# A change to a kernel

A Trainium2 kernel in Tile. Each change is traced through the code before it is run; then its result is given, and at the end why.

## The inputs

From the reference program:

~~~python
D_MODEL = 1024
BATCH = 1
SEQ = 256
DEPTH = 1
HEAD_DIM = 64
SB_HEADS = 8
SB_WIDTH = SB_HEADS * HEAD_DIM
RWKV_HEADS = 8
RWKV_WIDTH = RWKV_HEADS * HEAD_DIM
DECAY_RANK = 64
ICLR_RANK = 64
GATE_RANK = 128
RWKV_COLS = 3 * RWKV_WIDTH + DECAY_RANK + ICLR_RANK + GATE_RANK
IN_COLS = 3 * SB_WIDTH + RWKV_COLS + 2 * D_MODEL
PLE_DIM = 256
N_EXPERTS = 32
TOP_K = 4
EXPERT_HIDDEN = D_MODEL
SWIGLU_LIMIT = 7.0
SWIGLU_ALPHA = 1.702
Q_BLOCK = 128
MOE_BLOCK = 256
RMS_EPS = 1e-5
GN_EPS = 64e-5
kernel_name = "hybrid_stickbreak_rwkv7_moe_block"
_drawn_inputs = setup_inputs
def setup_inputs(seed: int = 0) -> dict:
    key = jax.random.key(seed)
    ks = jax.random.split(key, 32)
    L, D, E, F = DEPTH, D_MODEL, N_EXPERTS, EXPERT_HIDDEN
    nrm = lambda k, shape, s: jax.random.normal(k, shape, jnp.float32) * s
    return {
        "x": nrm(ks[0], (BATCH, SEQ, D), 1.0),
        "p": nrm(ks[1], (L, BATCH, SEQ, PLE_DIM), 1.0),
        "mix_norm_g": 1.0 + nrm(ks[2], (L, D), 0.02),
        "w_in": nrm(ks[3], (L, D, IN_COLS), D ** -0.5),
        "rwkv_mu": jax.random.uniform(ks[4], (L, RWKV_COLS), jnp.float32),
        "rwkv_w0": jax.random.uniform(ks[5], (L, RWKV_WIDTH), jnp.float32, -4.0, 1.0),
        "rwkv_w_up": nrm(ks[6], (L, DECAY_RANK, RWKV_WIDTH), 0.5 * DECAY_RANK ** -0.5),
        "rwkv_a0": nrm(ks[7], (L, RWKV_WIDTH), 0.1),
        "rwkv_a_up": nrm(ks[8], (L, ICLR_RANK, RWKV_WIDTH), ICLR_RANK ** -0.5),
        "rwkv_g_up": nrm(ks[9], (L, GATE_RANK, RWKV_WIDTH), GATE_RANK ** -0.5),
        "rwkv_k_k": 0.85 + nrm(ks[10], (L, RWKV_WIDTH), 0.05),
        "rwkv_k_a": 1.0 + nrm(ks[11], (L, RWKV_WIDTH), 0.05),
        "rwkv_r_k": nrm(ks[12], (L, RWKV_HEADS, HEAD_DIM), 0.1),
        "rwkv_lnx_w": 1.0 + nrm(ks[13], (L, RWKV_WIDTH), 0.02),
        "rwkv_lnx_b": nrm(ks[14], (L, RWKV_WIDTH), 0.01),
        "w_out_a": nrm(ks[15], (L, SB_WIDTH, D), SB_WIDTH ** -0.5),
        "w_out_b": nrm(ks[16], (L, RWKV_WIDTH, D), RWKV_WIDTH ** -0.5),
        "w_out": nrm(ks[17], (L, D, D), D ** -0.5),
        "ffn_norm_g": 1.0 + nrm(ks[18], (L, D), 0.02),
        "router_w": nrm(ks[19], (L, D, E), D ** -0.5),
        "router_b": nrm(ks[20], (L, E), 0.01),
        "exp_w1": nrm(ks[21], (L, E, D, 2 * F), D ** -0.5),
        "exp_b1": nrm(ks[22], (L, E, 2 * F), 0.01),
        "exp_w2": nrm(ks[23], (L, E, F, D), F ** -0.5),
        "exp_b2": nrm(ks[24], (L, E, D), 0.01),
        "ple_norm_g": 1.0 + nrm(ks[25], (L, D), 0.02),
        "ple_gate_w": nrm(ks[26], (L, D, D), D ** -0.5),
        "ple_proj_w": nrm(ks[27], (L, PLE_DIM, D), PLE_DIM ** -0.5),
        "final_norm_g": 1.0 + nrm(ks[28], (D,), 0.02),
    }
def setup_inputs(seed=0):
    import zlib
    import numpy as np
    out = dict(_drawn_inputs(seed))
    spreads = {}
    factors = {'rwkv_lnx_w': 2.733,
     'rwkv_lnx_b': 8.764,
     'exp_b1': 8.0,
     'exp_b2': 8.0,
     'ple_norm_g': 47.72,
     'final_norm_g': 7.513}
    for name, (base, spread) in spreads.items():
        noise = np.random.default_rng([zlib.crc32(name.encode()), seed]).standard_normal(out[name].shape)
        drawn = base * np.exp(spread * noise) if base else spread * noise
        out[name] = __import__('jax').numpy.asarray(drawn.astype(out[name].dtype))
    for name, factor in factors.items():
        out[name] = (out[name] * factor).astype(out[name].dtype)
    return out
~~~

## The kernel

This version passes the check below. Parts that the changes do not touch are left out, as marked.

~~~python
import math
from contextlib import ExitStack
import concourse.bass as bass
import concourse.tile as tile
from concourse import mybir
from concourse.bass import ds
from concourse._compat import with_exitstack
F32 = mybir.dt.float32
F32R = mybir.dt.float32r
I32 = mybir.dt.int32
U32 = mybir.dt.uint32
AF = mybir.ActivationFunctionType
OP = mybir.AluOpType
AX = mybir.AxisListType
PSUM = bass.MemoryType.PSUM
P = 128
D = 1024
KT = 8
S = 256
TB = 2
NE = 32
TOPK = 4
CAP = 64
SBW = 512
GN_EPS = 64e-5
# ... lines 26 to 32 stand in the diff
    tc: tile.TileContext,
    x, p, mix_norm_g, w_in, rwkv_mu, rwkv_w0, rwkv_w_up, rwkv_a0, rwkv_a_up,
    rwkv_g_up, rwkv_k_k, rwkv_k_a, rwkv_r_k, rwkv_lnx_w, rwkv_lnx_b,
    w_out_a, w_out_b, w_out, ffn_norm_g, router_w, router_b,
    exp_w1, exp_b1, exp_w2, exp_b2, ple_norm_g, ple_gate_w, ple_proj_w,
    final_norm_g, out,
    dbg=None, stop=99,
):
    nc = tc.nc
    V, A, G, PE = nc.vector, nc.scalar, nc.gpsimd, nc.tensor
    if dbg is None:
        dbg = lambda name, ap_: None
    x = x[0]
    p = p[0, 0]
    w_in = w_in[0]
    out = out[0]
    cst = ctx.enter_context(tc.tile_pool(name="cst", bufs=1))
    stream = ctx.enter_context(tc.tile_pool(name="stream", bufs=2))
    small = ctx.enter_context(tc.tile_pool(name="small", bufs=2))
    def mm(o, l, r, start, stop):
        PE.matmul(o, l, r, start=start, stop=stop)
    pro = ExitStack()
    gpool = pro.enter_context(tc.tile_pool(name="gpool", bufs=1, side="right"))
    apB = pro.enter_context(tc.tile_pool(name="apB", bufs=1, side="right"))
    apool_cm = ExitStack()
    ap_ = apool_cm.enter_context(tc.tile_pool(name="apool", bufs=1))
    x_sb = ap_.tile([P, TB, D], F32, tag="AR", name="x_sb")
    xv = x.rearrange("(tb q) d -> q tb d", q=P)
    for tb in range(TB):
# ... lines 62 to 65 left out
    def put_rows(key, ap, n):
        COL[key] = row[0]
        (A if key == "mix" else G).dma_start(prow[row[0]:row[0] + n, :], ap.rearrange("(n q) -> n q", q=P))
        row[0] += n
    put_rows("mix", mix_norm_g[0], 8)
    put_rows("mu", rwkv_mu[0], 14)
    put_rows("w0", rwkv_w0[0], 4)
    put_rows("a0", rwkv_a0[0], 4)
    put_rows("kk", rwkv_k_k[0], 4)
    put_rows("ka", rwkv_k_a[0], 4)
    put_rows("rk", rwkv_r_k[0].rearrange("h n -> (h n)"), 4)
    put_rows("lw", rwkv_lnx_w[0], 4)
    put_rows("lb", rwkv_lnx_b[0], 4)
    put_rows("ple", ple_norm_g[0], 8)
    put_rows("ffn", ffn_norm_g[0], 8)
    NROW = row[0]
    assert NROW == 66
    def load_piece(src, shape, pool=None):
# ... lines 84 to 92 stand in the diff
                wl.rearrange("q (a b) -> q a b", b=shape[1]))
    w_in_v = w_in.rearrange("(kt q) c -> q kt c", q=P)
    d0 = ap_.tile([P, P], F32, tag="d0", name="d0")
    G.iota(d0, pattern=[[1, P]], base=0, channel_multiplier=-1,
           allow_small_or_imprecise_dtypes=True)
    ident = cst.tile([P, P], F32, name="ident")
    V.tensor_scalar(ident, d0, 0.0, None, op0=OP.is_equal)
    ones = cst.tile([P, P], F32, name="ones")
    V.memset(ones, 1.0)
    triu = cst.tile([P, P], F32, name="triu")
    V.tensor_scalar(triu, d0, 0.0, None, op0=OP.is_gt)
    iota64 = cst.tile([P, 2, CAP], F32, name="iota64")
    G.iota(iota64, pattern=[[0, 2], [1, CAP]], base=1, channel_multiplier=0,
           allow_small_or_imprecise_dtypes=True)
    iota32 = cst.tile([P, NE], F32, name="iota32")
    G.iota(iota32, pattern=[[1, NE]], base=0, channel_multiplier=0,
           allow_small_or_imprecise_dtypes=True)
    i2 = cst.tile([P, CAP], F32, name="i2")
    V.tensor_tensor(i2, ident[:, 0:64], ident[:, 64:128], op=OP.add)
# ... lines 112 to 114 left out
    V.tensor_copy(identr, ident)
    tri_ge = ap_.tile([P, P], F32, tag="tri_ge", name="tri_ge")
    V.tensor_scalar(tri_ge, d0, 0.0, None, op0=OP.is_le)
# ... lines 118 to 124 left out
    V.tensor_tensor(rowi, rowi, coli, op=OP.bitwise_xor)
# ... lines 126 to 128 left out
    V.tensor_scalar(blk, xg, 64.0, None, op0=OP.is_lt)
    ltm = ap_.tile([P, P], F32, tag="e6", name="ltm")
    V.tensor_scalar(ltm, d0, 0.0, None, op0=OP.is_lt)
    V.tensor_tensor(xg, xg, ltm, op=OP.mult)
# ... lines 133 to 135 left out
    for l in range(6):
        V.tensor_tensor(lvl[:, l, :], lvl[:, l, :], lvl[:, l + 1, :], op=OP.subtract)
    V.tensor_tensor(lvl, lvl, ident.unsqueeze(1).to_broadcast([P, 7, P]), op=OP.add)
# ... lines 139 to 142 left out
    V.tensor_scalar(hge, hsel, 0.0, None, op0=OP.is_ge)
    V.scalar_tensor_tensor(hsel, hsel, 64.0, hge, op0=OP.is_lt, op1=OP.mult)
    pps_cm = ExitStack()
    pps = pps_cm.enter_context(tc.tile_pool(name="pps", bufs=2, space=PSUM))
    def bank(tag, bufs):
        return pps.tile([P, 512], F32, tag=tag, name=tag, bufs=bufs)
    def rstd_of(ss, n, scale, eps, tag):
        ms = small.tile([P, n], F32, tag=tag + "m", name=tag + "m")
        V.tensor_scalar(ms, ss, scale, eps, op0=OP.mult, op1=OP.add)
        r = small.tile([P, n], F32, tag=tag + "r", name=tag + "r")
        G.tensor_tensor(r, ms, nhalf[:, 0:n], op=OP.pow)
        return r
    def norm_T(src, junk, gcols, hH, hL, tag):
        ss = small.tile([P, TB], F32, tag="nss", name="nss")
        for tb in range(TB):
            A.activation(junk[tb], src[:, tb, :], AF.Square, accum_out=ss[:, tb:tb + 1])
        rs = rstd_of(ss, TB, 1.0 / D, RMS_EPS, "n")
        for tb in range(TB):
            if tb == 0:
                V.tensor_scalar(junk[tb], src[:, tb, :], rs[:, tb:tb + 1], None, op0=OP.mult)
            else:
                A.activation(junk[tb], src[:, tb, :], AF.Copy, scale=rs[:, tb:tb + 1])
        for k2 in range(4):
            ps = bank(tag, 2)
            for i in range(2):
                for tb in range(TB):
                    kt = 2 * k2 + i
                    PE.transpose(ps[:, i * 256 + tb * 128:i * 256 + (tb + 1) * 128],
                                 junk[tb][:, kt * P:(kt + 1) * P], ident)
            for i in range(2):
                kt = 2 * k2 + i
                pv = ps[:, i * 256:(i + 1) * 256]
                A.activation(hH[:, kt, :], pv, AF.Copy, scale=gcols[:, kt:kt + 1])
                V.scalar_tensor_tensor(hL[:, kt, :], pv, gcols[:, kt:kt + 1], hH[:, kt, :].bitcast(F32),
                                       op0=OP.mult, op1=OP.subtract)
    pc = cst.tile([P, NROW], F32, name="pc")
    psp = bank("z", 2)
    PE.transpose(psp[:, 0:NROW], prow, ident[0:NROW, 0:NROW])
    V.tensor_copy(pc, psp[:, 0:NROW])
    def col(key, i=0, n=1):
        return pc[:, COL[key] + i:COL[key] + i + n]
    omu = ap_.tile([P, 14], F32, tag="omu", name="omu")
    V.tensor_scalar(omu, col("mu", 0, 14), -1.0, 1.0, op0=OP.mult, op1=OP.add)
    oka = ap_.tile([P, 4], F32, tag="oka", name="oka")
    V.tensor_scalar(oka, col("ka", 0, 4), -1.0, 1.0, op0=OP.mult, op1=OP.add)
    def z_T(w, ps):
        wh, wl = w
        for i in range(2):
            o = ps[:, i * 256:(i + 1) * 256]
            cs = slice(i * P, (i + 1) * P)
            for kt in range(KT):
                mm(o, wh[:, kt, cs], hTH[:, kt, :], kt == 0, False)
                mm(o, wh[:, kt, cs], hTL[:, kt, :], False, False)
                mm(o, wl[:, kt, cs], hTH[:, kt, :], False, kt == KT - 1)
                if kt % 4 == 3:
                    yield 0
    def z_tok(w, ps, lH, lL):
        wh, wl = w
        for tb in range(TB):
            o = ps[:, tb * 256:(tb + 1) * 256]
            ts_ = slice(tb * P, (tb + 1) * P)
            for kt in range(KT):
                mm(o, lH[:, kt, ts_], wh[:, kt, :], kt == 0, False)
                mm(o, lL[:, kt, ts_], wh[:, kt, :], False, False)
                mm(o, lH[:, kt, ts_], wl[:, kt, :], False, kt == KT - 1)
                if kt % 4 == 3:
                    yield 0
    def run(gen):
        for _ in gen:
            pass
    def e4(tag):
        return ap_.tile([P, 4, S], F32, tag=tag, name="t_" + tag)
    def flat(t):
        return t.rearrange("q a b -> q (a b)")
    def lerp(ps, dst, m):
        for i in range(2):
            mu = col("mu", m + i)
            pv = ps[:, i * 256:(i + 1) * 256]
            A.activation(dst[:, i, :], pv, AF.Copy, scale=omu[:, m + i:m + i + 1])
            V.scalar_tensor_tensor(dst[:, i, 1:S], pv[:, 0:S - 1], mu, dst[:, i, 1:S],
                                   op0=OP.mult, op1=OP.add)
# ... lines 224 to 230 left out
    def load_next():
        if pos[0] < len(plan):
# ... lines 233 to 240 left out
            st_q.append((load_piece(src, sh), sh))
    def split_next():
        if pos[1] < len(plan):
            pos[1] += 1
            st, sh = st_q.pop(0)
            wq.append(split_piece(st, sh))
            load_next()
    def next_w():
# ... lines 249 to 251 left out
        return wq.pop(0)
    for _ in range(2):
        load_next()
    dbg("@norm", None)
    hTH = ap_.tile([P, KT, S], F32R, tag="hTH", name="hTH")
    hTL = ap_.tile([P, KT, S], F32R, tag="hTL", name="hTL")
    junk = [ap_.tile([P, D], F32, tag=f"e{tb + 1}", name="junk") for tb in range(TB)]
# ... lines 259 to 265 left out
    lo = ap_.tile([P, 2, S], F32, tag="e8", name="lo")
    ps = bank("z", 2)
# ... lines 268 to 274 left out
        ps = bank("z", 2)
# ... lines 276 to 278 left out
    sg = e4("e4")
    a_t = e4("e5")
    g_t = e4("e6")
    for which in range(3):
        for c in range(2):
            ps = bank("r", 2)
            for i in range(2):
                j = 2 * c + i
                o = ps[:, i * 256:(i + 1) * 256]
                cs = slice(j * P, (j + 1) * P)
                if which == 0:
                    mm(o, wua[0:64, cs], lo[0:64, 0, :], True, True)
                elif which == 1:
                    mm(o, wua[64:128, cs], lo[64:128, 0, :], True, True)
                else:
                    mm(o, gup[:, cs], lo[:, 1, :], True, True)
            for i in range(2):
                j = 2 * c + i
                o = ps[:, i * 256:(i + 1) * 256]
                if which == 0:
                    A.activation(sg[:, j, :], o, AF.Sigmoid, bias=col("w0", j))
                elif which == 1:
                    A.activation(a_t[:, j, :], o, AF.Sigmoid, bias=col("a0", j))
            if which == 2:
                V.tensor_copy(flat(g_t[:, 2 * c:2 * c + 2, :]), ps)
# ... lines 304 to 308 left out
    sg8 = sg.rearrange("q j (b t) -> q (j b) t", t=P)
    Ls8 = Ls.rearrange("q j (b t) -> q (j b) t", t=P)
    for u in range(8):
        V.tensor_tensor_scan(Ls8[:, u, :], ones, sg8[:, u, :], 0.0, OP.mult, OP.add)
    Lm = e4("e8")
    Lm8 = Lm.rearrange("q j (b t) -> q (j b) t", t=P)
    V.tensor_tensor(Lm8, Ls8, Ls8[:, :, 63:64].to_broadcast([P, 8, P]), op=OP.subtract)
    V.tensor_tensor(sg, Lm, sg, op=OP.subtract)
    svx = small.tile([P, 4], F32, tag="svx", name="svx")
    V.tensor_tensor(svx, Lm[:, :, P - 1], Ls[:, :, P + 63], op=OP.add)
    Dk = e4("e9")
    A.activation(Dk, Lm, AF.Exp, scale=-CDEC)
    Di = e4("e10")
    A.activation(Di, Lm, AF.Exp, scale=CDEC)
    sv = small.tile([P, 4], F32, tag="sv", name="sv")
    A.activation(sv, svx, AF.Exp, scale=-CDEC)
    Dp = e4("e7")
    A.activation(Dp, sg, AF.Exp, scale=-CDEC)
    dbg("@kk", None)
    pss = bank("r", 2)
    for tb in range(TB):
        for j in range(4):
            mm(pss[:, tb * 8 + 2 * j:tb * 8 + 2 * j + 2], kk2[:, j, tb * P:(tb + 1) * P],
               blk[:, 0:P:64], True, True)
    ssk = small.tile([P, 16], F32, tag="ssk", name="ssk")
    V.tensor_scalar(ssk, pss[:, 0:16], 1e-24, None, op0=OP.max)
# ... lines 335 to 338 left out
        for tb in range(TB):
# ... lines 340 to 348 left out
        ps = bank("z", 2)
# ... lines 350 to 369 left out
    V.tensor_tensor(kp, kp, k_t, op=OP.mult)
    AR = ap_.tile([P, 4, 2, S], F32, tag="AR", name="AR")
    V.scalar_tensor_tensor(AR[:, :, 0, :], kkn, -1.0, Dp, op0=OP.mult, op1=OP.mult)
    V.tensor_tensor(a_t, kkn, a_t, op=OP.mult)
    V.tensor_tensor(AR[:, :, 1, :], r_t, Dk, op=OP.mult)
    V.tensor_tensor(a_t, a_t, Di, op=OP.mult)
    Bt = a_t
    Kt = Di
    V.tensor_tensor(Kt, kp, Di, op=OP.mult)
# ... lines 379 to 387 left out
    def rwkv_chain():
        gram = {}
        MT, T, TT, X = {}, {}, {}, {}
        for tb in range(TB):
            dbg(f"@gram{tb}", None)
            MT[tb] = ap_.tile([P, 8, P], F32R, tag=("e7", "e14")[tb], name="MT")
            for h in range(8):
                j, pp = divmod(h, 2)
                rows = slice(pp * 64, pp * 64 + 64)
                cs = slice(tb * P, (tb + 1) * P)
# ... lines 398 to 410 left out
        for tb in range(TB):
# ... lines 412 to 440 left out
        for tb in range(TB):
# ... lines 442 to 484 left out
        for tb in range(TB):
# ... lines 486 to 552 left out
        pss = bank("t", 4)
        for tb in range(TB):
# ... lines 555 to 561 left out
        V.tensor_tensor(yc, yc, g_t, op=OP.mult)
# ... lines 563 to 567 left out
        for n in bcast_heads(rv, psb, "t", 4):
            yield n
        for c in range(2):
            ycv = flat(yc[:, 2 * c:2 * c + 2, :])
            V.tensor_tensor(ycv, ycv, psb[c], op=OP.mult)
            V.tensor_tensor(ycv, ycv, flat(bv[:, 2 * c:2 * c + 2, :]), op=OP.add)
            A.activation(flat(ybH[:, 2 * c:2 * c + 2, :]), ycv, AF.Copy)
            V.tensor_tensor(flat(ybL[:, 2 * c:2 * c + 2, :]), ycv,
                            flat(ybH[:, 2 * c:2 * c + 2, :]).bitcast(F32), op=OP.subtract)
# ... lines 577 to 579 left out
    def gate_chunk(key):
        ps = bank("z", 2)
        dbg("@gates", None)
        for n in z_T(next_w(), ps):
            yield n
        i = len(gates)
        gt = gpool.tile([P, 2, S], F32, tag=f"gate{i}" if i < 4 else f"gm0_{i - 4}", name=f"gate{i}")
        gates[key] = gt
        A.activation(flat(gt), ps, AF.Sigmoid)
    def att_pair(j, qc, kc, vc):
# ... lines 590 to 593 left out
        for pp in range(2):
            rows = slice(pp * 64, pp * 64 + 64)
            ps = bank("r", 2)
            mm(ps[:, 0:256], kc[rows, ji, 0:P], qc[rows, ji, :], True, True)
            mm(ps[:, 256:384], kc[rows, ji, P:S], qc[rows, ji, P:S], True, True)
            A.activation(t[:, pp, :], ps[:, 0:384], AF.Abs, scale=0.125)
            V.tensor_scalar(z[:, pp, :], ps[:, 0:384], 0.125, None, op0=OP.mult)
        A.activation(t, t, AF.Exp, scale=-1.0)
        A.activation(t, t, AF.Ln, bias=1.0)
        V.scalar_tensor_tensor(t, z, 0.0, t, op0=OP.max, op1=OP.add)
# ... lines 604 to 607 left out
        yield 5
        for pp in range(2):
            ps = bank("r", 2)
            mm(ps[:, 0:P], tri_ge, t[:, pp, 0:P], True, True)
            mm(ps[:, P:S], tri_ge, t[:, pp, P:S], True, False)
            mm(ps[:, P:S], ones, t[:, pp, S:384], False, True)
            mm(ps[:, S:384], tri_ge, t[:, pp, S:384], True, True)
            V.tensor_tensor(z[:, pp, :], z[:, pp, :], ps[:, 0:384], op=OP.subtract)
# ... lines 616 to 620 left out
        yield 4
        ps = bank("r", 2)
        for pp in range(2):
            o = ps[pp * 64:pp * 64 + 64, :]
            vs = slice((2 * ji + pp) * 64, (2 * ji + pp + 1) * 64)
            mm(o[:, 0:P], vc[:, 0, vs], z[:, pp, 0:P], True, True)
            mm(o[:, P:S], vc[:, 0, vs], z[:, pp, P:S], True, False)
            mm(o[:, P:S], vc[:, 1, vs], z[:, pp, S:384], False, True)
        A.activation(yaH[:, j, :], ps[:, 0:S], AF.Copy)
        V.tensor_tensor(yaL[:, j, :], ps[:, 0:S], yaH[:, j, :].bitcast(F32), op=OP.subtract)
    def qkv(c, box):
        for i in range(3):
            dbg("@qkv", None)
            ps = bank("z", 2)
            t = ap_.tile([P, 2, S], F32, tag=f"qkv{i}", name=f"qkv{i}", bufs=1)
            w = next_w()
            for n in (z_tok(w, ps, hTH, hTL) if i == 2 else z_T(w, ps)):
                yield n
            if i == 1:
                V.tensor_copy(flat(t), ps)
            else:
                A.activation(flat(t), ps, AF.Copy)
            box.append(t)
    def chain(*gens):
        for g in gens:
            for n in g:
                yield n
    def mix(main, fill):
        for n in main:
            yield 0
            for _ in range(n):
                if next(fill, None) is None:
                    break
                yield 0
    def outproj(key, yH, yL):
        for c in range(2):
            dbg("@oproj", None)
            wh, wl = next_w()
            for c2 in range(2):
                ps = bank("z", 2)
                for i in range(2):
                    o = ps[:, i * 256:(i + 1) * 256]
                    cs = slice((2 * c2 + i) * P, (2 * c2 + i + 1) * P)
                    for j in range(4):
                        mm(o, wh[:, j, cs], yH[:, j, :], j == 0, False)
                        mm(o, wh[:, j, cs], yL[:, j, :], False, False)
                        mm(o, wl[:, j, cs], yH[:, j, :], False, j == 3)
                    yield 0
                gt = gates[key, 2 * c + c2]
                V.tensor_tensor(flat(gt), flat(gt), ps, op=OP.mult)
    def fill_gen():
        box = []
        for n in qkv(0, box):
            yield n
# ... lines 675 to 677 left out
        for n in mix(chain(att_pair(0, *box), att_pair(1, *box)), rest):
            yield n
        for n in rest:
            yield n
        for n in qkv(1, qkv1):
            yield n
        rest = chain(gate_chunk(("b", 0)), gate_chunk(("b", 1)), gate_chunk(("b", 2)), gate_chunk(("b", 3)))
        for n in mix(chain(att_pair(2, *qkv1), att_pair(3, *qkv1)), rest):
            yield n
        for n in rest:
            yield n
        for n in outproj("a", yaH, yaL):
            yield n
    fill = fill_gen()
    for n in rwkv_chain():
        for _ in range(n):
            next(fill, None)
# ... lines 695 to 697 left out
    apool_cm.close()
    ex = ctx.enter_context(tc.tile_pool(name="ex", bufs=1, reuse_waits="tile"))
    acc = ex.tile([P, TB, D], F32, name="acc")
    for tb in range(TB):
        nc.sync.dma_start(acc[:, tb, :], xv[:, tb, :])
    gB = ex.tile([P, D], F32, tag="y", name="gB", bufs=3)
    nc.sync.dma_start(gB, ffn_norm_g[0:1, :].partition_broadcast(P))
    rb = ex.tile([P, NE], F32, name="rb")
    nc.sync.dma_start(rb, router_b[0:1, :].partition_broadcast(P))
    rw = ex.tile([P, KT, NE], F32, name="rw")
    nc.sync.dma_start(rw, router_w[0].rearrange("(kt q) e -> q kt e", q=P))
    V.tensor_tensor(rw, rw, col("ffn", 0, 8).unsqueeze(2).to_broadcast([P, KT, NE]), op=OP.mult)
    mH, mL = [], []
    for c in range(4):
        ga, gb = gates["a", c], gates["b", c]
        V.tensor_tensor(ga, ga, gb, op=OP.add)
        mH.append(gpool.tile([P, 2, S], F32R, tag=f"gm1_{2 * c}", name=f"mH{c}"))
        mL.append(gpool.tile([P, 2, S], F32R, tag=f"gm1_{2 * c + 1}", name=f"mL{c}"))
        A.activation(mH[c], ga, AF.Copy)
        V.tensor_tensor(mL[c], ga, mH[c].bitcast(F32), op=OP.subtract)
    dbg("@wout", None)
    xT = ex.tile([P, KT, S], F32, tag="gu", name="xT")
    xg = [ex.tile([P, D], F32, tag="y", name="xg", bufs=3) for _ in range(TB)]
    ss4 = small.tile([P, TB, 4], F32, tag="ss4", name="ss4")
    lgp = bank("r", 2)
    def after(c):
        pst = bank("t", 4)
        for i in range(2):
            for tb in range(TB):
                PE.transpose(pst[:, i * 256 + tb * P:i * 256 + (tb + 1) * P],
                             acc[:, tb, (2 * c + i) * P:(2 * c + i + 1) * P], ident)
        A.activation(flat(xT[:, 2 * c:2 * c + 2, :]), pst, AF.Copy)
    for c in range(4):
        ps = bank("z", 2)
        cs = slice(c * 256, (c + 1) * 256)
        wh, wl = next_w()
        for tb in range(TB):
            o = ps[:, tb * 256:(tb + 1) * 256]
            ts_ = slice(tb * P, (tb + 1) * P)
            for kt in range(KT):
                lH, lL = mH[kt // 2][:, kt % 2, ts_], mL[kt // 2][:, kt % 2, ts_]
                mm(o, lH, wh[:, kt, :], kt == 0, False)
                mm(o, lL, wh[:, kt, :], False, False)
                mm(o, lH, wl[:, kt, :], False, kt == KT - 1)
        V.tensor_tensor(acc[:, :, cs], acc[:, :, cs], ps.rearrange("q (a b) -> q a b", b=256), op=OP.add)
        for tb in range(TB):
            sqj = ex.tile([P, 256], F32, tag="sqj", name="sqj")
            A.activation(sqj, acc[:, tb, cs], AF.Square, accum_out=ss4[:, tb, c:c + 1])
            G.tensor_tensor(xg[tb][:, cs], acc[:, tb, cs], gB[:, cs], op=OP.mult)
# ... lines 747 to 749 left out
    dbg("x1", acc)
    dbg("@route", None)
    ss = small.tile([P, TB], F32, tag="nss", name="ss2")
    V.tensor_reduce(ss, ss4, axis=AX.X, op=OP.add)
    rs = rstd_of(ss, TB, 1.0 / D, RMS_EPS, "n")
    for tb in range(TB):
        for kt in range(KT):
            mm(lgp[:, tb * NE:(tb + 1) * NE], xT[:, kt, tb * P:(tb + 1) * P], rw[:, kt, :], kt == 0, kt == KT - 1)
    lg = ex.tile([P, TB, NE], F32, name="lg")
    mx = ex.tile([P, TB, 8], F32, name="mx")
    ix = ex.tile([P, TB, 8], U32, name="ix")
    for tb in range(TB):
        V.scalar_tensor_tensor(lg[:, tb, :], lgp[:, tb * NE:(tb + 1) * NE], rs[:, tb:tb + 1], rb,
                               op0=OP.mult, op1=OP.add)
# ... lines 764 to 767 left out
    V.tensor_tensor(gt, mx[:, :, 0:TOPK], mx[:, :, 0:1].to_broadcast([P, TB, TOPK]), op=OP.subtract)
# ... lines 769 to 771 left out
    oh = ex.tile([P, TB * TOPK, NE], F32, name="oh")
    V.tensor_tensor(oh, iota32.unsqueeze(1).to_broadcast([P, TB * TOPK, NE]),
                    ixf.rearrange("q b k -> q (b k)").unsqueeze(2).to_broadcast([P, TB * TOPK, NE]),
                    op=OP.is_equal)
    mask = ex.tile([P, TB, NE], F32, name="mask")
    V.tensor_reduce(mask, oh.rearrange("q (b k) e -> q b e k", k=TOPK), axis=AX.X, op=OP.add)
    rkp = bank("r", 2)
    mm(rkp[:, 0:NE], triu, mask[:, 0, :], True, True)
    mm(rkp[:, NE:2 * NE], triu, mask[:, 1, :], True, False)
    mm(rkp[:, NE:2 * NE], ones, mask[:, 0, :], False, True)
    mm(rkp[:, 2 * NE:3 * NE], ones, mask[:, 0, :], True, False)
    mm(rkp[:, 2 * NE:3 * NE], ones, mask[:, 1, :], False, True)
    slot = ex.tile([P, TB, NE], F32, name="slot")
    V.scalar_tensor_tensor(slot, rkp[:, 0:2 * NE].rearrange("q (b e) -> q b e", e=NE), 1.0, mask,
                           op0=OP.add, op1=OP.mult)
    gsum = small.tile([P, TB], F32, tag="gsum", name="gsum")
    V.tensor_reduce(gsum, gt, axis=AX.X, op=OP.add)
    V.reciprocal(gsum, gsum)
    V.tensor_tensor(gt, gt, gsum.unsqueeze(2).to_broadcast([P, TB, TOPK]), op=OP.mult)
    V.tensor_tensor(oh, oh, gt.rearrange("q b k -> q (b k)").unsqueeze(2).to_broadcast([P, TB * TOPK, NE]),
                    op=OP.mult)
    Wg = ex.tile([P, TB, NE], F32, name="Wg")
    V.tensor_reduce(Wg, oh.rearrange("q (b k) e -> q b e k", k=TOPK), axis=AX.X, op=OP.add)
    dbg("Wg", Wg)
    cnt = small.tile([P, 1], F32, tag="cnt", name="cnt")
    V.tensor_reduce(cnt, rkp[:, 2 * NE:3 * NE], axis=AX.X, op=OP.max)
    cnti = small.tile([P, 1], I32, tag="cnti", name="cnti")
    V.tensor_copy(cnti, cnt)
    over = nc.values_load(cnti[0:1, 0:1], min_val=0, max_val=S)
    wov_g = ex.tile([P, TB, NE], F32, name="wov_g")
    V.scalar_tensor_tensor(wov_g, slot, float(CAP), Wg, op0=OP.is_gt, op1=OP.mult)
    hfH = ex.tile([P, TB, D], F32R, tag="hfH", name="hfH")
    hfL = ex.tile([P, TB, D], F32R, tag="hfL", name="hfL")
    for tb in range(TB):
        A.activation(hfH[:, tb, :], xg[tb], AF.Copy, scale=rs[:, tb:tb + 1])
        V.scalar_tensor_tensor(hfL[:, tb, :], xg[tb], rs[:, tb:tb + 1], hfH[:, tb, :].bitcast(F32),
                               op0=OP.mult, op1=OP.subtract)
    dbg("hf", hfH)
    pps_cm.close()
    pro.close()
    if stop <= 2:
        return
    dbg("@setup", None)
    st2 = ctx.enter_context(tc.tile_pool(name="st2", bufs=1, side="right", reuse_waits="tile"))
# ... lines 816 to 843 stand in the diff
            ptr[0] += 1
            k, e, n, hh = seq[i]
            src = {"w1": w1v[e], "w2": w2v[e], "pg": gwv}[k][:, hh * 4:hh * 4 + 4, n * 512:(n + 1) * 512]
            if i % NST < 2:
                ldq.append(load_piece(src, (4, 512)))
            else:
                st = st2.tile([P, 2048], F32, tag="st2", name="st2", bufs=NST - 2)
                nc.sync.dma_start(st.rearrange("q (a b) -> q a b", b=512), src)
                ldq.append(st)
    def issue_splits(upto):
# ... lines 854 to 906 stand in the diff
            gt_t[e] = (xbank("gT"), xbank("uT"))
        for i in range(2):
            for f in (2 * n, 2 * n + 1):
                mm(gt_t[e][i][:, f * 64:(f + 1) * 64], gu_t[e][:, i, f * P:(f + 1) * P], i2, True, True)
    def swiglu(e):
# ... lines 912 to 951 stand in the diff
    ps = xbank("m", 2)
    for tb in range(TB):
        PE.transpose(ps[0:NE, tb * P:(tb + 1) * P], Wg[:, tb, :], ident)
    V.tensor_copy(wgT, ps[0:NE, 0:S])
    for tb in range(TB):
        for n in range(2):
            cs = slice(n * 512, (n + 1) * 512)
            ps = xbank("sc")
            mm(ps, wgT[:, tb * P:(tb + 1) * P], b2s[:, cs], True, True)
# ... lines 961 to 976 stand in the diff
                cs = slice(n * 512, (n + 1) * 512)
                bb = ex.tile([P, 512], F32, tag="us", name="bb")
# ... lines 979 to 990 stand in the diff
                    V.tensor_tensor(gu, pss[tb], bb, op=OP.add)
                    g2 = gu.rearrange("q (f two) -> q two f", two=2)
                    gs = ex.tile([P, 512], F32, tag="gs", name="ogs")
                    V.tensor_scalar(gs[:, 0:256], g2[:, 0, :], 7.0, None, op0=OP.min)
                    A.activation(gs[:, 256:512], gs[:, 0:256], AF.Sigmoid, scale=1.702)
                    V.tensor_tensor(gs[:, 0:256], gs[:, 0:256], gs[:, 256:512], op=OP.mult)
                    V.tensor_scalar(gs[:, 256:512], g2[:, 1, :], 7.0, -7.0, op0=OP.min, op1=OP.max)
                    V.scalar_tensor_tensor(gs[:, 0:256], gs[:, 256:512], 1.0, gs[:, 0:256],
                                           op0=OP.add, op1=OP.mult)
                    ps = xbank("m", 2)
                    for f in range(2):
                        PE.transpose(ps[:, f * P:(f + 1) * P], gs[:, f * P:(f + 1) * P], ident)
                    V.tensor_copy(hT[n // 2][:, 2 * (n % 2):2 * (n % 2) + 2, tb * P:(tb + 1) * P],
                                  ps[:, 0:256].rearrange("q (a b) -> q a b", b=P))
            for n in range(2):
# ... lines 1006 to 1012 stand in the diff
                        for k in range(2):
                            mm(pss[tb], hT[qq // 2][:, 2 * (qq % 2) + k, tb * P:(tb + 1) * P], st[:, k, :],
                               qq == 0 and k == 0, qq == 3 and k == 1)
# ... lines 1016 to 1046 stand in the diff
    nc.sync.dma_start(psb_, p.rearrange("(tb q) c -> q tb c", q=P))
    pw = ex.tile([P, 2, D], F32, tag="hfL", name="pw")
    nc.sync.dma_start(pw, ple_proj_w[0].rearrange("(kt q) d -> q kt d", q=P))
    pT = ex.tile([P, 2, S], F32, tag="sg", name="pT")
    ps = xbank("m", 2)
    for kt in range(2):
        for tb in range(TB):
            PE.transpose(ps[:, kt * 256 + tb * P:kt * 256 + (tb + 1) * P],
                         psb_[:, tb, kt * P:(kt + 1) * P], ident)
    V.tensor_copy(flat(pT), ps)
    pp_ = ex.tile([P, TB, D], F32, tag="hfH", name="pp_")
    for tb in range(TB):
        for n in range(2):
            ps = xbank("m", 2)
            for kt in range(2):
                mm(ps, pT[:, kt, tb * P:(tb + 1) * P], pw[:, kt, n * 512:(n + 1) * 512], kt == 0, kt == 1)
            A.activation(pp_[:, tb, n * 512:(n + 1) * 512], ps, AF.Copy)
    fB = ex.tile([P, D], F32, tag="y", name="fB", bufs=3)
    nc.sync.dma_start(fB, final_norm_g.unsqueeze(0).partition_broadcast(P))
    dbg("@plen", None)
    hn = [ex.tile([P, D], F32, tag="y", name="hn", bufs=3) for _ in range(TB)]
    hpH = [ex.tile([P, 4, S], F32R, tag="xp", name="hpH", bufs=2) for _ in range(2)]
    hpL = [ex.tile([P, 4, S], F32R, tag="hp", name="hpL", bufs=2) for _ in range(2)]
    ss = small.tile([P, TB], F32, tag="nss", name="ss3")
    for tb in range(TB):
        A.activation(hn[tb], acc[:, tb, :], AF.Square, accum_out=ss[:, tb:tb + 1])
    rs = rstd_of(ss, TB, 1.0 / D, RMS_EPS, "n")
    V.tensor_scalar(hn[0], acc[:, 0, :], rs[:, 0:1], None, op0=OP.mult)
    A.activation(hn[1], acc[:, 1, :], AF.Copy, scale=rs[:, 1:2])
    gcols = col("ple", 0, 8)
    for k2 in range(4):
        ps = xbank("gu", 2)
        for i in range(2):
            for tb in range(TB):
                kt = 2 * k2 + i
                PE.transpose(ps[:, i * 256 + tb * P:i * 256 + (tb + 1) * P],
                             hn[tb][:, kt * P:(kt + 1) * P], ident)
        for i in range(2):
            kt = 2 * k2 + i
            pv = ps[:, i * 256:(i + 1) * 256]
            A.activation(hpH[kt // 4][:, kt % 4, :], pv, AF.Copy, scale=gcols[:, kt:kt + 1])
            V.scalar_tensor_tensor(hpL[kt // 4][:, kt % 4, :], pv, gcols[:, kt:kt + 1],
                                   hpH[kt // 4][:, kt % 4, :].bitcast(F32), op0=OP.mult, op1=OP.subtract)
    dbg("@pleg", None)
    ss4 = small.tile([P, TB, 2], F32, tag="ss4", name="ss5")
    for n in range(2):
# ... lines 1093 to 1099 stand in the diff
                    mm(pss[tb], hpH[hh][:, k, ts_], wh[:, k, :], hh == 0 and k == 0, False)
                    mm(pss[tb], hpL[hh][:, k, ts_], wh[:, k, :], False, False)
                    mm(pss[tb], hpH[hh][:, k, ts_], wl[:, k, :], False, hh == 1 and k == 3)
        for tb in range(TB):
            sg_ = ex.tile([P, 512], F32, tag=("gs", "sg")[tb], name="psg")
            A.activation(sg_, pss[tb], AF.Sigmoid)
            V.tensor_tensor(sg_, sg_, pp_[:, tb, cs], op=OP.mult)
            V.tensor_tensor(acc[:, tb, cs], acc[:, tb, cs], sg_, op=OP.add)
            us = ex.tile([P, 512], F32, tag="us", name="psq")
            A.activation(us, acc[:, tb, cs], AF.Square, accum_out=ss4[:, tb, n:n + 1])
    dbg("@fin", None)
    ss = small.tile([P, TB], F32, tag="nss", name="ss6")
    V.tensor_reduce(ss, ss4, axis=AX.X, op=OP.add)
    rs = rstd_of(ss, TB, 1.0 / D, RMS_EPS, "n")
    ov = out.rearrange("(tb q) d -> q tb d", q=P)
    for tb in range(TB):
        for n in range(2):
            cs = slice(n * 512, (n + 1) * 512)
            V.scalar_tensor_tensor(acc[:, tb, cs], acc[:, tb, cs], rs[:, tb:tb + 1], fB[:, cs],
                                   op0=OP.mult, op1=OP.mult)
            (nc.sync if n == 0 else A).dma_start(ov[:, tb, cs], acc[:, tb, cs])
_INS = ["x", "p", "mix_norm_g", "w_in", "rwkv_mu", "rwkv_w0", "rwkv_w_up", "rwkv_a0", "rwkv_a_up",
        "rwkv_g_up", "rwkv_k_k", "rwkv_k_a", "rwkv_r_k", "rwkv_lnx_w", "rwkv_lnx_b",
        "w_out_a", "w_out_b", "w_out", "ffn_norm_g", "router_w", "router_b",
        "exp_w1", "exp_b1", "exp_w2", "exp_b2", "ple_norm_g", "ple_gate_w", "ple_proj_w",
        "final_norm_g"]
_OUTS = [((1, 256, 1024), "float32")]
def kernel(**inputs):
# ... lines 1128 to 1134 left out
    for name in _INS:
        a = _np.ascontiguousarray(inputs[name])
        arrays[f"in_{name}_dram"] = a
        args.append(nc.dram_tensor(f"in_{name}_dram", a.shape, _mybir.dt.from_np(a.dtype),
                                   kind="ExternalInput").ap())
    for i, (shape, dtype) in enumerate(_OUTS):
        dt = _mybir.dt.from_np(_np.dtype(dtype))
        args.append(nc.dram_tensor(f"out_{i}_dram", shape, dt, kind="ExternalOutput").ap())
# ... lines 1143 to 1146 left out
~~~

## The check

Each version is built for the chip and then run in the instruction-level simulator with its race detector on. The run must end, and the outputs must be finite and agree with the reference within bounds. A version can fail by a data race, a semaphore race, a deadlock, NaN or inf, wrong values, a read of memory that it has not written, or a refusal by the build. The simulator fills memory that was never written with NaN and refuses most reads of bytes that still belong to an earlier tile. Tile gives a tile its slot at its first write; tiles of one tag take their slots in the order in which the code first writes them, while other ready work may be reordered; a deadlock over slots is found when the kernel is built.

## Change 1, to the kernel above

~~~diff
--- before.py
+++ after.py
@@ -26,7 +26,8 @@
 RMS_EPS = 1e-5
 CDEC = math.exp(-0.5)
 NREF = 1
-OVF_AT = 3
+OVF_AT = 4
+SWL = 3
 @with_exitstack
 def tile_decoder_block(
     ctx: ExitStack,
@@ -84,9 +85,9 @@
         st = (pool or stream).tile([P, 2048], F32, tag="st", name="st", bufs=2)
         nc.sync.dma_start(st.rearrange("q (a b) -> q a b", b=shape[1]), src)
         return st
-    def split_piece(st, shape):
-        wh = stream.tile([P, 2048], F32R, tag="wh", name="wh", bufs=2)
-        wl = stream.tile([P, 2048], F32R, tag="wl", name="wl", bufs=2)
+    def split_piece(st, shape, pool=None):
+        wh = (pool or stream).tile([P, 2048], F32R, tag="wh", name="wh", bufs=1 if pool else 2)
+        wl = (pool or stream).tile([P, 2048], F32R, tag="wl", name="wl", bufs=1 if pool else 2)
         A.activation(wh, st, AF.Copy)
         V.tensor_tensor(wl, st, wh.bitcast(F32), op=OP.subtract)
         return (wh.rearrange("q (a b) -> q a b", b=shape[1]),
@@ -816,28 +817,29 @@
     xps = ctx.enter_context(tc.tile_pool(name="xps", bufs=1, space=PSUM, reuse_waits="tile"))
     def xbank(tag, bufs=1):
         return xps.tile([P, 512], F32, tag=tag, name=tag, bufs=bufs)
-    b1f = ex.tile([64, 2 * D], F32, tag="gu", name="b1f")
-    for i in range(2):
-        nc.sync.dma_start(b1f[32 * i:32 * i + 32, :], exp_b1[0])
-    b1s = ex.tile([64, 2 * D], F32R, name="b1s")
+    b1f = ex.tile([P, D], F32, tag="gu", name="b1f")
+    for i in range(4):
+        nc.sync.dma_start(b1f[32 * i:32 * i + 32, :], exp_b1[0][:, (i // 2) * D:(i // 2 + 1) * D])
+    b1s = ex.tile([P, D], F32R, name="b1s")
     A.activation(b1s, b1f, AF.Copy)
-    V.tensor_tensor(b1s[32:64, :], b1f[32:64, :], b1s[32:64, :].bitcast(F32), op=OP.subtract)
-    ohb = ex.tile([64, NE], F32R, name="ohb")
-    V.tensor_scalar(ohb, i2[0:64, 0:NE], 0.5, None, op0=OP.mult)
-    V.tensor_scalar(ohb[32:64, :], i2[32:64, 32:64], 0.5, None, op0=OP.mult)
+    for i in (32, 96):
+        V.tensor_tensor(b1s[i:i + 32, :], b1f[i:i + 32, :], b1s[i:i + 32, :].bitcast(F32), op=OP.subtract)
+    ohb = ex.tile([P, NE], F32R, name="ohb")
+    for i in range(4):
+        V.tensor_scalar(ohb[32 * i:32 * i + 32, :], i2[32 * i:32 * i + 32, 32 * (i % 2):32 * (i % 2) + 32], 0.5,
+                        None, op0=OP.mult)
     w1v = exp_w1[0].rearrange("e (kt q) f -> e q kt f", q=P)
     w2v = exp_w2[0].rearrange("e (kt q) f -> e q kt f", q=P)
     gwv = ple_gate_w[0].rearrange("(kt q) c -> q kt c", q=P)
     seq = []
     for e in range(NE + 1):
-        for n in range(4):
-            if e < NE:
-                seq += [("w1", e, n, 0), ("w1", e, n, 1)]
-            if e > 0 and n < 2:
-                seq += [("w2", e - 1, n, 0), ("w2", e - 1, n, 1)]
+        w1p = [("w1", e, n, hh) for n in range(4) for hh in range(2)] if e < NE else []
+        w2p = [("w2", e - 1, n, hh) for n in range(2) for hh in range(2)] if e > 0 else []
+        seq += w1p[:6] + w2p[:2] + w1p[6:] + w2p[2:] if e < NE - 1 else w1p + w2p
     seq += [("pg", 0, n, h) for n in range(2) for h in range(2)]
     ldq, spq, ptr = [], {}, [0, 0]
     NST = 8
+    NW = 3
     def issue_loads(upto):
         while ptr[0] < min(upto, len(seq)):
             i = ptr[0]
@@ -854,53 +856,59 @@
         while ptr[1] < min(upto, len(seq)):
             i = ptr[1]
             ptr[1] += 1
-            spq[seq[i]] = split_piece(ldq.pop(0), (4, 512))
+            spq[seq[i]] = split_piece(ldq.pop(0), (4, 512), st2 if i % 3 == 2 else None)
             issue_loads(i + 1 + NST)
-    def piece(key):
-        i = seq.index(key)
-        issue_splits(i + 2)
-        return spq.pop(key)
     issue_loads(NST)
-    xp_t, pt_t, gu_t, gt_t, hp_t, y_t = {}, {}, {}, {}, {}, {}
-    def prep(e):
+    p_t, xp_t, xs_t, pp_t, pt_t, gu_t, gt_t, hp_t, y_t, ps_t = ({} for _ in range(10))
+    i64 = iota64.rearrange("q a b -> q (a b)")
+    def onehots(e):
         dbg("@prep", None)
         p1 = ex.tile([P, TB, CAP], F32R, tag="p1", name="p1", bufs=2)
         p2 = ex.tile([P, TB, P], F32, tag="p2", name="p2", bufs=2)
-        i64 = iota64.rearrange("q a b -> q (a b)")
         for tb in range(TB):
             G.tensor_scalar(p1[:, tb, :], iota64[:, 0, :], slot[:, tb, e:e + 1], None, op0=OP.is_equal)
+        for tb in range(TB):
             G.tensor_scalar(p2[:, tb, :], i64, slot[:, tb, e:e + 1], Wg[:, tb, e:e + 1],
                             op0=OP.is_equal, op1=OP.mult)
-        xp = ex.tile([P, KT, P], F32R, tag="xp", name="xp", bufs=2)
-        for k2 in range(2):
-            ps = xbank("m", 2)
-            for k in range(4):
-                kt = 4 * k2 + k
-                for i, hf in enumerate((hfH, hfL)):
-                    for tb in range(TB):
-                        mm(ps[:, k * P + i * 64:k * P + i * 64 + 64], hf[:, tb, kt * P:(kt + 1) * P],
-                           p1[:, tb, :], tb == 0, tb == 1)
-            A.activation(flat(xp[:, 4 * k2:4 * k2 + 4, :]), ps, AF.Copy)
-        xp_t[e] = xp
-        ps = xbank("m", 2)
-        for tb in range(TB):
-            PE.transpose(ps[:, tb * P:(tb + 1) * P], p2[:, tb, :], ident)
-        pt = ex.tile([P, S], F32, tag="pt", name="pt", bufs=3)
-        A.activation(pt, ps[:, 0:S], AF.Copy)
-        pt_t[e] = pt
-    def m1(e, n):
+        p_t[e] = (p1, p2)
+    def gather(e, kt):
+        dbg("@prep", None)
+        if kt == 0:
+            xp_t[e] = ex.tile([P, KT, P], F32R, tag="xp", name="xp", bufs=2)
+        if kt % 4 == 0:
+            xs_t[e] = xbank("m", 2)
+        ps = xs_t[e]
+        for i, hf in enumerate((hfH, hfL)):
+            for tb in range(TB):
+                mm(ps[:, (kt % 4) * P + i * 64:(kt % 4) * P + i * 64 + 64], hf[:, tb, kt * P:(kt + 1) * P],
+                   p_t[e][0][:, tb, :], tb == 0, tb == 1)
+    def gather_out(e, k2):
+        A.activation(flat(xp_t[e][:, 4 * k2:4 * k2 + 4, :]), xs_t[e], AF.Copy)
+    def scat_T(e):
+        dbg("@prep", None)
+        ps = pp_t[e] = xbank("m", 2)
+        for tb in range(TB):
+            PE.transpose(ps[:, tb * P:(tb + 1) * P], p_t[e][1][:, tb, :], ident)
+    def scat_out(e):
+        pt_t[e] = ex.tile([P, S], F32, tag="pt", name="pt", bufs=4)
+        A.activation(pt_t[e], pp_t[e][:, 0:S], AF.Copy)
+    def m1(e, n, hh, wh, wl):
         dbg("@m1", None)
+        if hh == 0:
+            ps = ps_t["gu", e, n] = xbank("gu", 2)
+            rows = slice(64 * (n // 2), 64 * (n // 2) + 64)
+            mm(ps, ohb[rows, e:e + 1].to_broadcast([64, P]), b1s[rows, (n % 2) * 512:(n % 2 + 1) * 512],
+               True, False)
+        ps = ps_t["gu", e, n]
+        for k in range(4):
+            kt = 4 * hh + k
+            mm(ps, xp_t[e][:, kt, :], wh[:, k, :], False, False)
+            mm(ps, xp_t[e][:, kt, :], wl[:, k, :], False, kt == 7)
+    def m1_out(e, n):
         if n == 0:
             gu_t[e] = ex.tile([P, 2, D], F32, tag="gu", name="gu")
-        ps = xbank("gu", 2)
-        mm(ps, ohb[:, e:e + 1].to_broadcast([64, P]), b1s[:, n * 512:(n + 1) * 512], True, False)
-        for hh in range(2):
-            wh, wl = piece(("w1", e, n, hh))
-            for k in range(4):
-                kt = 4 * hh + k
-                mm(ps, xp_t[e][:, kt, :], wh[:, k, :], False, False)
-                mm(ps, xp_t[e][:, kt, :], wl[:, k, :], False, kt == 7)
-        A.activation(gu_t[e][:, :, n * 256:(n + 1) * 256], ps.rearrange("q (f two) -> q two f", two=2), AF.Copy)
+        A.activation(gu_t[e][:, :, n * 256:(n + 1) * 256],
+                     ps_t.pop(("gu", e, n)).rearrange("q (f two) -> q two f", two=2), AF.Copy)
     def tr(e, n):
         dbg("@tr", None)
         if n == 0:
@@ -912,40 +920,55 @@
         dbg("@sw", None)
         gp, up = gt_t.pop(e)
         gs = ex.tile([P, 512], F32, tag="gs", name="gs")
+        us = ex.tile([P, 512], F32, tag="us", name="us")
+        sg_ = ex.tile([P, 512], F32, tag="sg", name="sg_")
         V.tensor_scalar(gs, gp, 7.0, None, op0=OP.min)
-        sg_ = ex.tile([P, 512], F32, tag="sg", name="sg_")
+        V.tensor_scalar(us, up, 7.0, -7.0, op0=OP.min, op1=OP.max)
+        yield
         A.activation(sg_, gs, AF.Sigmoid, scale=1.702)
-        us = ex.tile([P, 512], F32, tag="us", name="us")
-        V.tensor_scalar(us, up, 7.0, -7.0, op0=OP.min, op1=OP.max)
         G.tensor_tensor(gs, gs, sg_, op=OP.mult)
+        yield
         V.scalar_tensor_tensor(us, us, 1.0, gs, op0=OP.add, op1=OP.mult)
-        hp = ex.tile([P, KT, P], F32R, tag="hp", name="hp", bufs=2)
+        yield
+        hp = hp_t[e] = ex.tile([P, KT, P], F32R, tag="hp", name="hp", bufs=2)
         u3 = us.rearrange("q (a b) -> q a b", b=64)
         A.activation(hp[:, :, 0:64], u3, AF.Copy)
+        yield
         V.tensor_tensor(hp[:, :, 64:P], u3, hp[:, :, 0:64].bitcast(F32), op=OP.subtract)
-        hp_t[e] = hp
-    def m2(e, n):
+    def m2(e, n, hh, wh, wl):
         dbg("@m2", None)
+        if hh == 0:
+            ps_t["y"] = xbank("y", 1)
+        for k in range(4):
+            kt = 4 * hh + k
+            mm(ps_t["y"], hp_t[e][:, kt, :], wh[:, k, :], kt == 0, False)
+            mm(ps_t["y"], hp_t[e][:, kt, :], wl[:, k, :], False, kt == 7)
+    def m2_out(e, n):
         if n == 0:
             y_t[e] = ex.tile([P, D], F32, tag="y", name="y", bufs=3)
-        ps = xbank("y", 1)
-        for hh in range(2):
-            wh, wl = piece(("w2", e, n, hh))
-            for k in range(4):
-                kt = 4 * hh + k
-                mm(ps, hp_t[e][:, kt, :], wh[:, k, :], kt == 0, False)
-                mm(ps, hp_t[e][:, kt, :], wl[:, k, :], False, kt == 7)
-        A.activation(y_t[e][:, n * 512:(n + 1) * 512], ps, AF.Copy)
-    def scatter(e):
+        A.activation(y_t[e][:, n * 512:(n + 1) * 512], ps_t["y"], AF.Copy)
+    def scatter(e, u):
         dbg("@sc", None)
-        for tb in range(TB):
-            for n in range(2):
-                ps = xbank("sc")
-                cs = slice(n * 512, (n + 1) * 512)
-                for i, ee in enumerate((e - 1, e)):
-                    mm(ps, pt_t[ee][:, tb * P:(tb + 1) * P], y_t[ee][:, cs], i == 0, i == 1)
-                V.tensor_tensor(acc[:, tb, cs], acc[:, tb, cs], ps, op=OP.add)
-    prep(0)
+        n, tb = divmod(u, 2)
+        ps = ps_t["sc"] = xbank("sc")
+        cs = slice(n * 512, (n + 1) * 512)
+        for i, ee in enumerate((e - 1, e)):
+            mm(ps, pt_t[ee][:, tb * P:(tb + 1) * P], y_t[ee][:, cs], i == 0, i == 1)
+    def scatter_out(e, u):
+        n, tb = divmod(u, 2)
+        cs = slice(n * 512, (n + 1) * 512)
+        V.tensor_tensor(acc[:, tb, cs], acc[:, tb, cs], ps_t["sc"], op=OP.add)
+    def nexts(g):
+        return lambda: next(g, None)
+    ms = ExitStack()
+    ms.enter_context(tc.manual_schedule())
+    onehots(0)
+    for kt in range(8):
+        gather(0, kt)
+        if kt % 4 == 3:
+            gather_out(0, kt // 4)
+    scat_T(0)
+    scat_out(0)
     b2s = ex.tile([NE, D], F32, tag="y", name="b2s", bufs=3)
     nc.sync.dma_start(b2s, exp_b2[0])
     wgT = ex.tile([NE, S], F32, name="wgT")
@@ -961,16 +984,16 @@
             V.tensor_tensor(acc[:, tb, cs], acc[:, tb, cs], ps, op=OP.add)
     def overflow():
         dbg("@ovf", None)
-        hf = [ex.tile([P, D], F32, tag="y", name="hf", bufs=3) for _ in range(TB)]
-        hfT = ex.tile([P, KT, S], F32, tag="gu", name="hfT")
-        for tb in range(TB):
-            V.tensor_tensor(hf[tb], hfH[:, tb, :].bitcast(F32), hfL[:, tb, :].bitcast(F32), op=OP.add)
+        hfT = [ex.tile([P, 4, S], F32, tag="hp", name="hfT", bufs=2) for _ in range(2)]
+        for tb in range(TB):
+            hf = ex.tile([P, D], F32, tag="gu", name="hf")
+            V.tensor_tensor(hf, hfH[:, tb, :].bitcast(F32), hfL[:, tb, :].bitcast(F32), op=OP.add)
             for kt in range(KT):
-                ps = xbank("m", 2)
-                PE.transpose(ps[:, 0:P], hf[tb][:, kt * P:(kt + 1) * P], ident)
-                V.tensor_copy(hfT[:, kt, tb * P:(tb + 1) * P], ps[:, 0:P])
+                ps = xbank("gu", 2)
+                PE.transpose(ps[:, 0:P], hf[:, kt * P:(kt + 1) * P], ident)
+                V.tensor_copy(hfT[kt // 4][:, kt % 4, tb * P:(tb + 1) * P], ps[:, 0:P])
         with tc.For_i(0, NE, 1) as ei:
-            hT = [ex.tile([P, 4, S], F32, tag=t, name="hT", bufs=2) for t in ("hp", "xp")]
+            hT = [ex.tile([P, 4, S], F32, tag=t, name="hT", bufs=n) for t, n in (("y", 3), ("xp", 2))]
             wcol = small.tile([P, TB], F32, tag="wcol", name="wcol", bufs=1)
             V.tensor_copy(wcol, wov_g[:, :, ds(ei, 1)].rearrange("q b o -> q (b o)"))
             for n in range(4):
@@ -979,12 +1002,12 @@
                 nc.sync.dma_start(bb, exp_b1[0, ds(ei, 1), cs].partition_broadcast(P))
                 pss = [xbank("gu", 2) for _ in range(TB)]
                 for qq in range(4):
-                    st = ex.tile([P, 2, 512], F32, tag="y", name="ow", bufs=3)
+                    st = ex.tile([P, 2, 512], F32, tag="gu", name="ow")
                     nc.sync.dma_start(st, exp_w1[0, ds(ei, 1), qq * 256:(qq + 1) * 256, cs].rearrange(
                         "o (kt q) f -> q (o kt) f", q=P))
                     for tb in range(TB):
                         for k in range(2):
-                            mm(pss[tb], hfT[:, 2 * qq + k, tb * P:(tb + 1) * P], st[:, k, :],
+                            mm(pss[tb], hfT[qq // 2][:, 2 * (qq % 2) + k, tb * P:(tb + 1) * P], st[:, k, :],
                                qq == 0 and k == 0, qq == 3 and k == 1)
                 for tb in range(TB):
                     gu = ex.tile([P, 512], F32, tag="sg", name="ogu")
@@ -1006,7 +1029,7 @@
                 cs = slice(n * 512, (n + 1) * 512)
                 pss = [xbank("gu", 2) for _ in range(TB)]
                 for qq in range(4):
-                    st = ex.tile([P, 2, 512], F32, tag="y", name="ow2", bufs=3)
+                    st = ex.tile([P, 2, 512], F32, tag="gu", name="ow2")
                     nc.sync.dma_start(st, exp_w2[0, ds(ei, 1), qq * 256:(qq + 1) * 256, cs].rearrange(
                         "o (kt q) f -> q (o kt) f", q=P))
                     for tb in range(TB):
@@ -1016,31 +1039,56 @@
                 for tb in range(TB):
                     V.scalar_tensor_tensor(acc[:, tb, cs], pss[tb], wcol[:, tb:tb + 1], acc[:, tb, cs],
                                            op0=OP.mult, op1=OP.add)
-    for e in range(NE + 1):
-        if e == OVF_AT:
+    first = {}
+    for i, (k, e, n, hh) in enumerate(seq):
+        first.setdefault((k, e), i)
+        first[k, e, n, hh] = i
+    pre, post = {}, {}
+    def due(d, i, fn, *a):
+        d.setdefault(i, []).append((fn, a))
+    NP = first["pg", 0]
+    for e in range(NE):
+        b = first["w1", e]
+        if e + 1 < NE:
+            due(pre, b, onehots, e + 1)
+            for kt in range(8):
+                due(post, b + kt, gather, e + 1, kt)
+            due(pre, b + 4, gather_out, e + 1, 0)
+            due(pre, b + 8, gather_out, e + 1, 1)
+            c = b + 7 if e == 0 else b + 9
+            due(post, c, scat_T, e + 1)
+            due(pre, c + 1, scat_out, e + 1)
+        for n in range(4):
+            c = first["w1", e, n, 1]
+            due(pre, c + 1, m1_out, e, n)
+            due(post, c + 1, tr, e, n)
+        g = swiglu(e)
+        c = first["w1", e, 3, 1]
+        for i in range(5):
+            due(post, c + (SWL + i if e + 1 < NE else 1 + i // 2), nexts(g))
+        for n in range(2):
+            due(pre, first["w2", e, n, 1] + 1, m2_out, e, n)
+        if e % 2 == 1:
+            c = first["w2", e, 1, 1] + 1
+            for u in range(4):
+                i = c + 2 * u if e < NE - 1 else c + u
+                due(post, i, scatter, e, u)
+                due(pre, i + 1, scatter_out, e, u)
+    issue_splits(NW - 1)
+    for i in range(NP + 6):
+        if i == first.get(("w1", OVF_AT)):
             with tc.If(over > CAP):
                 overflow()
-        if e < NE:
-            m1(e, 0)
-        if e > 0:
-            m2(e - 1, 0)
-        if e < NE:
-            m1(e, 1)
-            tr(e, 0)
-        if e > 0:
-            m2(e - 1, 1)
-        if e < NE:
-            m1(e, 2)
-            tr(e, 1)
-        if e > 0 and e % 2 == 0:
-            scatter(e - 1)
-        if e < NE:
-            m1(e, 3)
-            tr(e, 2)
-            if e + 1 < NE:
-                prep(e + 1)
-            tr(e, 3)
-            swiglu(e)
+        for fn, a in pre.pop(i, []):
+            fn(*a)
+        if i < NP:
+            issue_splits(i + NW)
+            k, e, n, hh = seq[i]
+            (m1 if k == "w1" else m2)(e, n, hh, *spq.pop(seq[i]))
+        for fn, a in post.pop(i, []):
+            fn(*a)
+    assert not pre and not post
+    ms.close()
     dbg("x2", acc)
     dbg("@ple", None)
     psb_ = ex.tile([P, TB, 256], F32, tag="gs", name="psb_")
@@ -1093,7 +1141,8 @@
         pss = [xbank(t) for t in ("gT", "uT")]
         cs = slice(n * 512, (n + 1) * 512)
         for hh in range(2):
-            wh, wl = piece(("pg", 0, n, hh))
+            issue_splits(NP + 2 * n + hh + NW)
+            wh, wl = spq.pop(("pg", 0, n, hh))
             for tb in range(TB):
                 ts_ = slice(tb * P, (tb + 1) * P)
                 for k in range(4):
~~~

### Trace

**Step 1. The diff, hunk by hunk.**
- Constants: `OVF_AT` 3→4, new `SWL = 3`.
- `split_piece`: optional pool, so tags `wh`/`wl` can also live in `st2` with one buffer.
- Bias: `b1f`/`b1s` become [128, 1024] and `ohb` [128, 32].
- `seq`: new order of w1 and w2 pieces. `NW = 3`.
- `issue_splits`: every third piece goes to `st2`. `piece` is removed.
- `prep` becomes `onehots`, `gather`, `gather_out`, `scat_T`, `scat_out`. `pt` bufs 3→4.
- `m1`, `m2` and `scatter` split into matmuls and evacuations. `swiglu` becomes a generator with four yields.
- `manual_schedule` is entered around the expert loop.
- `overflow`: tiles move among tags `gu`, `hp`, `y`, `xp`, and `m` to `gu` in PSUM.
- The driver loop is replaced by `pre`/`post` tables.
- The ple loop takes pieces from `spq`.

**Step 2. Split slots.** At trip i, `issue_splits(i + NW)` makes splits up to index i+2. Pieces 0, 1, 3, 4 use the two `stream` slots, and 2, 5 use the single `st2` slot. At i=3, piece 5 takes the slot of piece 2, whose matmuls were issued at trip 2. At i=2, piece 4 takes the slot of piece 1, also consumed. `split_piece` for index 383+ continues the same rotation. In the ple loop, trip 384 calls `issue_splits(NP + NW)`, clipped by `len(seq)` = 388. Three live pieces in three slots: closed.

**Step 3. Space.** `st2` holds 6×8 KiB plus 16 KiB = 64 KiB. `stream` holds 48 KiB. The printed `ex` tags (acc 8, y 12, gu 8, hfH and hfL 16, xp 8, hp 8, b1s 4, pt 4, p1 and p2 3, gs/us/sg 6, the rest about 6) come to about 83 KiB. `cst` and `small` add a few KiB. That is about 200 of 208 KiB; some hidden tiles cannot be counted, so the total stays an estimate, with no printed line pushing it over.

**Step 4. PSUM banks.** `m` 2, `gu` 2, `gT` 1, `uT` 1, `y` 1, `sc` 1 make 8 banks. No new tag appears, so it fits.

**Step 5. Bias operands.** Rows 0–31 and 64–95 of `b1s` hold the rounded part, and rows 32–63 and 96–127 the residue, for the two column halves. `ohb` block i reads `i2` columns `32 * (i % 2)`. With `i2[q, c]` = 1 where q mod 64 = c, partition 96+e picks column 32+e. The factor 0.5 needs a check: `b1f` is unscaled, and `i2` sums `hi+lo` copies. `xp` has hi tokens in columns 0–63 and lo in 64–127; the bias is added to all 128 rows and `i2` adds both rows, so half each is right. `m1` takes rows 64·(n//2) of both operands, which share a start at 0 or 64. Legal.

**Step 6. The order of `seq`.** e=0 gives w1 at 0–7. e=1 gives w1 n=0..2 at 8–13, then w2(0,0,0) and w2(0,0,1) at 14 and 15, w1 n=3 at 16 and 17, and w2(0,1,·) at 18 and 19. For e from 1 to 30, b = 8+12(e−1). e=31 has w1 at 368–375, w2(30) at 376–379, and w2(31) at 380–383. NP = 384.

**Step 7. gather and scatter tables.** For e=0, gathers for expert 1 are at post 0..7, and the outs at pre 4 and pre 8. m1(1) first reads `xp_t[1]` at trip 8, after pre 8. `scat_T(1)` is at post 7 and `scat_out` at pre 8. A middle expert has b=20: `m1` of the next expert runs at 32, and the outs are at 24 and 28. Nothing reads early here.

**Step 8. When is swiglu finished relative to m2?** Question: is `hp_t[e]` fully written before m2 reads it? Five `nexts(g)` calls are placed at post `c + (SWL + i)`; the fourth runs `A.activation(hp[:, :, 0:64], u3, AF.Copy)` and the fifth runs `V.tensor_tensor(hp[:, :, 64:P], ...)`.
- Middle, e=1: b=8, c = 17, calls at 20..24. w2(1,0,0) is at 20+6 = 26. Fine.
- Last, e=31: c=375, calls at 376, 376, 377, 377, 378; w2(31) starts at 380. Fine.
- First, e=0: c = `first["w1", 0, 3, 1]` = 7, because expert 0 has no w2 pieces between its w1 pieces. Calls fall at 10, 11, 12, 13, 14. w2(0,0,0) is trip 14.

**Step 9. Trip 14 in order.** The loop body runs the `pre` list, then `(m1 if k == "w1" else m2)(e, n, hh, *spq.pop(seq[i]))`, then the `post` list. So `m2(0,0,0)` is issued first. It reads `hp_t[0][:, kt, :]` for kt 0..3, all 128 columns. `hp_t[0]` exists, since the fourth call at post 13 assigned it and wrote columns 0–63. Columns 64–127 are written only at post 14, afterwards. Does any other line write them? The tile is new at post 13, the first `hp` of this pool in the printed code, and `hp[:, :, 64:P]` has one writer. Tile derives dependencies from program order, so the later write becomes a WAR on the matmul and cannot precede it. The matmul reads columns of a tile that nobody has filled. Those bytes are either never written or left by an earlier pool's tiles.

**Step 10. The remaining places.** Overflow sits at i = `first["w1", 4]` = 44. `gu_t[3]` was drained by `tr` at post 42, swiglu(3) starts at post 44, and one `xp` slot holds expert 4 while `hT` takes the other. `y_t[2]` holds one of three `y` slots. No cycle appears. The last scatter, for e=31, is at posts 384..387 and pres 385..388, inside range 390, so the final assertion holds.

**Step 11. Weighing.** One fault is certain on every schedule: the first `m2` reads the residue half of `hp` one issue position before its only write. It happens at trip 14, ahead of anything in the overflow or ple parts. The expected failure is a refused read of unwritten or foreign bytes.

Verdict before the run: it reads memory that it has not written, or goes out of bounds (chance of passing: 4 in 100).

### Result

The version read memory that it had not written, or went out of bounds.

~~~text
RuntimeError: Attempt to read data for sbuf tensor hp_3562 (id: 329) accessed memory that's potentially conflicting with
  - YT_1349 (line 485, id: 119)
~~~

## Trying a fix

Steps 8 and 9 found this fault. The message's `hp_3562` (id 329) is `hp_t[0]`, whose unfilled residue columns still belong to the earlier pool's `YT_1349` (line 485, id 119). Expert 0's fifth `swiglu` call must come no later than post 13, before its first `m2`.

~~~diff
--- before.py
+++ after.py
@@ -1066,5 +1066,5 @@
         c = first["w1", e, 3, 1]
         for i in range(5):
-            due(post, c + (SWL + i if e + 1 < NE else 1 + i // 2), nexts(g))
+            due(post, min(c + (SWL + i if e + 1 < NE else 1 + i // 2), first["w2", e] - 1), nexts(g))
         for n in range(2):
             due(pre, first["w2", e, n, 1] + 1, m2_out, e, n)
~~~

Expert 0's calls fall at 10, 11, 12, 13, 13, so both halves of `hp` precede trip 14; all other experts keep their places. Lowering `SWL` to 2 would instead start `swiglu(3)` at post 43, leaving its single `gs` and `us` live across the overflow at 44. No tile is added, and post 10 still runs `swiglu(0)` before `tr(1, 0)` takes its bank. A later fault that the first one hid remains the main risk. Chance of passing: 88 in 100.

The patched version passed the check.

The pass confirms the cause: with both halves of `hp` issued by trip 13, the refused read is gone. The patch cures it; it was not run on a chip. It gives up the one-trip gap between expert 0's last two calls. "must come no later than post 13" is too strict: trip 14's `pre` list also precedes `m2`. "the earlier pool's `YT_1349`" guesses at a left-out line. No other printed place had to change for the version to pass.

## Why change 1 failed

The stated check refuses most reads of bytes that still belong to an earlier tile, and Tile takes dependencies from program order, so a write issued after its reader cannot feed it. Before the change, `swiglu(e)` ran whole at the end of one pass of the expert loop and `m2(e, 0)` came in the next.

The result on a chip would be wrong too. By the code, the residue columns become rows 64 to 127 of `y`, which `scatter` adds into `acc`, so stale bytes would enter the result.

The trace in hindsight. The forecast was right; steps 8 and 9 decided it. One clause of step 2 is false, without effect on the verdict: at trip 384 `issue_splits(NP + NW)` asks for 387, which `len(seq)` = 388 does not clip; the clip first acts at trip 386, which asks for 389. The result settles the doubt in step 9 between never-written bytes and an earlier tile's in favour of the latter. The patched version shares the doubtful parts, so its pass settles that the space of step 3, estimated partly over left-out tiles, is enough, and that the overflow branch in step 10 builds. Whether that branch's body executes is not shown. No second fault was named.

To carry over. When straight-line stages become a table of pre and post callbacks, compute the trip of the last producer and of the first consumer for every item whose place in the order differs from a middle one's, the first and the last among them, and for one in the middle, and within one trip check which list runs first.
